# A change to a kernel

A Trainium2 kernel in Tile. Each change is traced through the code before it is run; then its result is given, and at the end why.

## The inputs

From the reference program:

~~~python
D_MODEL = 2048
BATCH = 1
SEQ = 256
DEPTH = 2
SSM_EXPAND = 2
D_INNER = SSM_EXPAND * D_MODEL
SSM_HEAD_DIM = 64
SSM_HEADS = D_INNER // SSM_HEAD_DIM
SSM_GROUPS = 8
SSM_STATE = 128
CONV_WIDTH = 4
CHUNK = 256
GN = SSM_GROUPS * SSM_STATE
CONV_DIM = D_INNER + 2 * GN
IN_PROJ_DIM = D_INNER + CONV_DIM + SSM_HEADS
N_Q_HEADS = 32
N_KV_HEADS = 4
HEAD_DIM = 64
WINDOW = 128
BLOCK = 128
KV_DIM = N_KV_HEADS * HEAD_DIM
D_FF = -(-8 * D_MODEL // (3 * 256)) * 256
N_A_LAYERS = DEPTH // 2
N_B_LAYERS = DEPTH - N_A_LAYERS
EPS = 1e-6
kernel_name = "yoco_ssd_swa_sink_alibi_sandwich"
_drawn_inputs = setup_inputs
def setup_inputs(seed: int = 0) -> dict:
    key = jax.random.key(seed)
    ks = jax.random.split(key, 20)
    f32 = jnp.float32
    nA, nB = N_A_LAYERS, N_B_LAYERS
    def normal(k, shape, scale):
        return jax.random.normal(k, shape, f32) * scale
    x = jax.random.normal(ks[0], (BATCH, SEQ, D_MODEL), f32)
    norm_w = 1.0 + normal(ks[1], (DEPTH, 4, D_MODEL), 0.02)
    ssm_w_in = normal(ks[2], (nA, D_MODEL, IN_PROJ_DIM), D_MODEL ** -0.5)
    ssm_conv_w = normal(ks[3], (nA, CONV_WIDTH, CONV_DIM), CONV_WIDTH ** -0.5)
    ssm_conv_b = normal(ks[4], (nA, CONV_DIM), 0.01)
    dt0 = jnp.exp(jax.random.uniform(ks[5], (nA, SSM_HEADS), f32, np.log(1e-3), np.log(1e-1)))
    ssm_dt_bias = dt0 + jnp.log(-jnp.expm1(-dt0))
    ssm_A_log = jnp.log(jax.random.uniform(ks[6], (nA, SSM_HEADS), f32, 1.0, 16.0))
    ssm_D = 1.0 + normal(ks[7], (nA, SSM_HEADS), 0.02)
    ssm_norm_w = 1.0 + normal(ks[8], (nA, D_INNER), 0.02)
    ssm_w_out = normal(ks[9], (nA, D_INNER, D_MODEL), D_INNER ** -0.5)
    kv_norm_w = 1.0 + normal(ks[10], (D_MODEL,), 0.02)
    w_kv = normal(ks[11], (D_MODEL, 2 * KV_DIM), D_MODEL ** -0.5)
    attn_w_q = normal(ks[12], (nB, D_MODEL, N_Q_HEADS * HEAD_DIM), D_MODEL ** -0.5)
    attn_sinks = normal(ks[13], (nB, N_Q_HEADS), 0.5)
    attn_w_o = normal(ks[14], (nB, N_Q_HEADS * HEAD_DIM, D_MODEL), (N_Q_HEADS * HEAD_DIM) ** -0.5)
    ffn_w_gate = normal(ks[15], (DEPTH, D_MODEL, D_FF), D_MODEL ** -0.5)
    ffn_w_up = normal(ks[16], (DEPTH, D_MODEL, D_FF), D_MODEL ** -0.5)
    ffn_w_down = normal(ks[17], (DEPTH, D_FF, D_MODEL), D_FF ** -0.5)
    return {"x": x, "norm_w": norm_w,
            "ssm_w_in": ssm_w_in, "ssm_conv_w": ssm_conv_w, "ssm_conv_b": ssm_conv_b,
            "ssm_dt_bias": ssm_dt_bias, "ssm_A_log": ssm_A_log, "ssm_D": ssm_D,
            "ssm_norm_w": ssm_norm_w, "ssm_w_out": ssm_w_out,
            "kv_norm_w": kv_norm_w, "w_kv": w_kv,
            "attn_w_q": attn_w_q, "attn_sinks": attn_sinks, "attn_w_o": attn_w_o,
            "ffn_w_gate": ffn_w_gate, "ffn_w_up": ffn_w_up, "ffn_w_down": ffn_w_down}
def setup_inputs(seed=0):
    import zlib
    import numpy as np
    out = dict(_drawn_inputs(seed))
    spreads = {}
    factors = {'ssm_conv_b': 3.985,
     'ssm_D': 4.529,
     'ssm_norm_w': 2.796,
     'kv_norm_w': 4.181,
     'attn_sinks': 6.683}
    for name, (base, spread) in spreads.items():
        noise = np.random.default_rng([zlib.crc32(name.encode()), seed]).standard_normal(out[name].shape)
        drawn = base * np.exp(spread * noise) if base else spread * noise
        out[name] = __import__('jax').numpy.asarray(drawn.astype(out[name].dtype))
    for name, factor in factors.items():
        out[name] = (out[name] * factor).astype(out[name].dtype)
    return out
~~~

## The kernel

This version passes the check below. Parts that the changes do not touch are left out, as marked.

~~~python
from contextlib import ExitStack
import concourse.bass as bass
import concourse.tile as tile
from concourse import mybir
from concourse.masks import make_identity
from concourse._compat import with_exitstack
F32 = mybir.dt.float32
F32R = mybir.dt.float32r
AF = mybir.ActivationFunctionType
ALU = mybir.AluOpType
AX = mybir.AxisListType
P = 128
T = 256
NT = 2
D = 2048
KD = D // P
DI = 4096
NG = 8
FF = 5632
KF = FF // P
EPS = 1e-6
NH = 64
CW = 512
HW = CW // 2
SUB = 2
RAWB = 5
CVB = 4
SPAIRS = 3
def both(*pairs):
    return [(c, i) for i in pairs for c in "AB"]
def pair_order(kts, npairs, lead, each, last_a):
    rest = range(npairs, kts // SUB)
    a_ = [("A", i) for i in rest]
    b_ = [("B", i) for i in rest]
    n = lead + each * npairs
    na = len(a_) - last_a
    subs = a_[:na] + b_[: n - na]
    seq = subs[:lead]
    for i in range(npairs):
        seq += [("M", i)] + subs[lead + each * i : lead + each * (i + 1)]
    return seq + [("E", 0)] + a_[na:] + b_[n - na :]
UNIT = both(3) + [("M", 0)] + both(4) + [("M", 1)] + both(5) + [("M", 2), ("E", 0)] + both(6, 7)
DOWN = [pair_order(KF, 6, 8, 3, 4), pair_order(KF, 8, 2, 2, 4)]
WOUT = [pair_order(DI // P, 3, 13, 3, 2), pair_order(DI // P, 6, 2, 2, 3)]
class Weights:
    def __init__(self, nc, pool, specs, scaled, raw_ahead=RAWB - 1, cv_ahead=CVB - 1):
        self.nc, self.pool, self.specs, self.scaled = nc, pool, specs, scaled
        self.raw_ahead, self.cv_ahead = raw_ahead, cv_ahead
        self.subs, self.first = [], {}
        for i, (key, ap) in enumerate(specs):
            if isinstance(ap, tuple):
                if ap[0] == "b":
                    for part in ("a", "g", "13", "24"):
                        self.subs.append((i, part, SUB, CW, key + part))
                continue
            a = ap.shape[1]
            n = ap.shape[2]
            per = (SUB * CW) // n
            for s in range(0, a, per):
                self.first.setdefault(key, len(self.subs))
                self.subs.append((i, s, per, n, key))
        self.raw = []
        self.cv = []
        self.pin = lambda ins: ins
        self.pos = 0
    def _load(self, upto):
        while len(self.raw) < min(upto, len(self.specs)):
            key, ap = self.specs[len(self.raw)]
            if isinstance(ap, tuple):
                t = self.pool.tile([P, 2, CW], F32, tag="raw", name="raw", bufs=RAWB)
                for k in range(2):
                    self.nc.sync.dma_start(t[:, k : k + 1, :], ap[1 + k])
            else:
                _, a, n = ap.shape
                t = self.pool.tile([P, a, n], F32, tag="raw", name="raw", bufs=RAWB)
                self.nc.sync.dma_start(t[:], ap)
            self.raw.append(t)
    def _mixed(self, i, part):
        ta, tb = self.raw[i - 1], self.raw[i]
        return {"a": lambda: ta[:], "g": lambda: tb[:, 0:1, :], "13": lambda: self.t13[:],
                "24": lambda: self.t24[:]}[part]()
    def _sums(self, i):
        ta, tb = self.raw[i - 1], self.raw[i]
        t13, t24 = [self.spool.tile([P, 2, CW], F32, tag="t%d" % n, name="t%d" % n) for n in (13, 24)]
        self.t13, self.t24 = t13, t24
        for o, p, q in ((t13[:], ta[:], tb[:, 1:2, :].broadcast_to([P, 2, CW])),
                        (t24[:, 0, :], t13[:, 0, :], ta[:, 1, :]),
                        (t24[:, 1, :], t24[:, 0, :], tb[:, 0, :])):
            self.keep(self.nc.vector.tensor_tensor(o, p, q, ALU.add))
    def _convert(self, upto):
        nc = self.nc
        while len(self.cv) < min(upto, len(self.subs)):
            i, s, per, n, key = self.subs[len(self.cv)]
            self._load(i + 1)
            if isinstance(s, str):
                src = self._mixed(i, s)
                per = src.shape[1]
            else:
                src = self.raw[i][:, s : s + per, :]
            hi = self.pool.tile([P, per, n], F32R, tag="whi", name="whi", bufs=CVB)
            lo = self.pool.tile([P, per, n], F32R, tag="wlo", name="wlo", bufs=CVB)
            if key in self.scaled:
                k0 = per * (len(self.cv) - self.first[key])
                for k in range(per):
                    f = self.scaled[key][:, k0 + k : k0 + k + 1]
                    nc.scalar.activation(hi[:, k, :], src[:, k, :], AF.Copy, scale=f)
                    nc.vector.scalar_tensor_tensor(lo[:, k, :], src[:, k, :], f, hi[:, k, :].bitcast(F32),
                                                   ALU.mult, ALU.subtract)
            else:
                self.pin(nc.scalar.copy(hi[:], src))
                self.pin(nc.vector.tensor_tensor(lo[:], src, hi[:].bitcast(F32), ALU.subtract))
            if s == "g":
                self._sums(i)
            self.cv.append((hi, lo))
    def start(self):
        self._load(1 + self.raw_ahead)
    def next(self, key):
        i, s, per, n, k = self.subs[self.pos]
        assert k == key, (k, key)
        self._load(i + 1)
        self._convert(self.pos + 1)
        self._load(i + 1 + self.raw_ahead)
        self._convert(self.pos + 1 + self.cv_ahead)
        r = self.cv[self.pos]
        self.cv[self.pos] = None
        self.pos += 1
        return r[0], r[1], s, per
@with_exitstack
def tile_yoco(ctx: ExitStack, tc: tile.TileContext, a: dict):
# ... lines 130 to 134 left out
    def wap(w, k0, nk, n0, nn):
        return w.rearrange("(kt p) n -> p kt n", p=P)[:, k0 : k0 + nk, n0 : n0 + nn]
    specs = []
    scaled = {}
    def add(key, w, kts, n0, nn=CW):
        nk = SUB * CW // nn
        for k in range(0, kts, nk):
            specs.append((key, wap(w, k, nk, n0, nn)))
    def add2(key, w, kts, n0):
        for i in range(2):
            add("%s_%d" % (key, i), w, kts, n0 + HW * i, HW)
    for half in range(2):
        if half == 0:
            for k in range(0, KD, 4):
                for i in range(2):
                    specs.append(("B0", wap(w_in, k, 4, 8192 + HW * i, HW)))
            specs.append(("dt", wap(w_in, 0, KD, 10240, 64)))
        else:
            add2("B1", w_in, KD, 8192 + CW)
        add2("C%d" % half, w_in, KD, 9216 + CW * half)
# ... lines 155 to 157 left out
    def add_pairs(key, order, *blocks):
        (wa, ca), (wb, cb) = blocks
        for kind, i in order:
            e, o = SUB * i, SUB * i + 1
            if kind == "M":
                specs.append((key + "M", ("a", wap(wa, e, 1, ca, CW), wap(wb, o, 1, cb, CW))))
                specs.append((key + "M", ("b", wap(wa, o, 1, ca, CW), wap(wb, e, 1, cb, CW))))
            elif kind != "E":
                w, c = blocks["AB".index(kind)]
                specs.append((key + kind, wap(w, e, SUB, c, CW)))
    for p in range(2):
        wo = a["ssm_w_out"][0]
        add_pairs("wout_%d" % p, WOUT[p], (wo, 2 * CW * p), (wo, 2 * CW * p + CW))
    def add_ffn(l):
        wg, wu = a["ffn_w_gate"][l], a["ffn_w_up"][l]
        for u in range(FF // CW):
            if u == 0:
                add("gate%d_%d" % (l, u), wg, KD, CW * u)
                add("up%d_%d" % (l, u), wu, KD, CW * u)
                continue
            add_pairs("unit%d_%d" % (l, u), UNIT, (wg, CW * u), (wu, CW * u))
        wd = a["ffn_w_down"][l]
        for p in range(2):
            add_pairs("down%d_%d" % (l, p), DOWN[p], (wd, 2 * CW * p), (wd, 2 * CW * p + CW))
    add_ffn(0)
    add("kv", a["w_kv"], KD, 0)
# ... lines 184 to 188 left out
    cpool = ctx.enter_context(tc.tile_pool(name="cpool", bufs=1))
    wpool = ctx.enter_context(tc.tile_pool(name="wpool", bufs=1))
    xtpool = ctx.enter_context(tc.tile_pool(name="xtpool", bufs=1))
    psum = ctx.enter_context(tc.tile_pool(name="psum", bufs=8, space=bass.MemoryType.PSUM))
    dram = ctx.enter_context(tc.tile_pool(name="dram", bufs=1, space=bass.MemoryType.DRAM))
    W = Weights(nc, wpool, specs, scaled)
    W.keep = tc.keep_in_program_order
    def bank():
        return psum.tile([P, CW], F32, tag="bank", name="bank")
    ident = cpool.tile([P, P], F32, tag="ident", name="ident")
    make_identity(nc, ident[:])
    neghalf = cpool.tile([P, 1], F32, tag="neghalf", name="neghalf")
    nc.gpsimd.memset(neghalf[:], -0.5)
    def rstd_of(pool, parts, n):
        ms = pool.tile([P, 1], F32, tag="ms", name="ms", bufs=4)
        if parts.shape[1] > 1:
            nc.vector.tensor_reduce(ms[:], parts, AX.X, ALU.add)
            nc.vector.tensor_scalar(ms[:], ms[:], 1.0 / n, EPS, ALU.mult, ALU.add)
        else:
            nc.vector.tensor_scalar(ms[:], parts, 1.0 / n, EPS, ALU.mult, ALU.add)
        rs = pool.tile([P, 1], F32, tag="rs", name="rs", bufs=4)
        nc.gpsimd.tensor_tensor(rs[:], ms[:], neghalf[:], ALU.pow)
        return rs
    def new_xt(pool=xtpool):
        xx = pool.tile([P, KD, 2, T], F32R, tag="xx", name="xx")
        return xx[:, :, 0, :], xx[:, :, 1, :], xx
    def split_bank(dh, dl, src):
        nc.scalar.copy(dh, src)
        nc.vector.tensor_tensor(dl, src, dh.bitcast(F32), ALU.subtract)
    def rstd_last(pool, pre, ss):
        ms = pool.tile([P, 1], F32, tag="ms", name="ms", bufs=4)
        nc.vector.tensor_scalar(ms[:], ss, 1.0 / D, pre, ALU.mult, ALU.add)
        rs = pool.tile([P, 1], F32, tag="rs", name="rs", bufs=4)
        nc.gpsimd.tensor_tensor(rs[:], ms[:], neghalf[:], ALU.pow)
        return rs
    def norm_stats(pool, h, t):
        ss = pool.tile([P, 4], F32, tag="ss", name="ss", bufs=4)
        for c in range(4):
            hs = h[:, t, CW * c : CW * (c + 1)]
            junk = pool.tile([P, CW], mybir.dt.bfloat16, tag="junk", name="junk", bufs=1)
            nc.scalar.activation(junk[:], hs, AF.Square, accum_out=ss[:, c : c + 1])
        return rstd_of(pool, ss[:], D)
    def to_xt(src, t, c, g, xt):
        xh, xl, _ = xt
# ... lines 233 to 246 left out
    def load_g(pool, vec, tag):
        g = pool.tile([P, D], F32, tag=tag, name=tag)
        nc.sync.dma_start(g[:], vec.rearrange("(o n) -> o n", o=1).broadcast_to([P, D]))
        return g
    gt = cpool.tile([P, 2, 4, KD], F32, tag="gt", name="gt")
    gkv = cpool.tile([P, KD], F32, tag="gkv", name="gkv")
# ... lines 253 to 255 left out
    ones_pp = cpool.tile([P, P], F32, tag="ones_pp", name="ones_pp")
    nc.gpsimd.memset(ones_pp[:], 1.0)
    def bb_mm(o, wh, wl, xx, kt, kts):
        def both():
            nc.tensor.matmul(o, wh, xx[:, kt, :, :].rearrange("p a t -> p (a t)"), start=(kt == 0),
                             stop=(kt == kts - 1))
        if kt == 0:
            both()
        nc.tensor.matmul(o[:, :T], wl, xx[:, kt, 0, :], start=False, stop=False)
        if kt:
            both()
    def b_form(key, xt, kts, hook=None, pre=None):
        xx = xt[2]
# ... lines 269 to 272 left out
        while k0 < kts:
            if pre is not None and k0:
                pre(k0)
            hi, lo, _, per = W.next(key)
# ... lines 277 to 285 left out
    def fold(o, bk):
        for ct in range(2):
            nc.scalar.copy(o[:, ct, :], bk[ct][:, T:])
            nc.vector.tensor_tensor(o[:, ct, :], bk[ct][:, :T], o[:, ct, :], ALU.add)
    def a_form(key, xt, kts, n0=0, nn=CW, hook=None):
        xh, xl = xt[:2]
        bk = [bank() for _ in range(NT)]
        k0 = 0
        while k0 < kts:
            hi, lo, _, per = W.next(key)
            for kk in range(per):
                a_mm(bk, xh, xl, hi, lo, kk, k0 + kk, kts, n0, nn)
            k0 += per
            if hook is not None:
                hook()
        return bk
    def a_mm(bk, xh, xl, hi, lo, kk, kt, kts, n0, nn, ts=range(NT)):
        for t in ts:
            o = bk[t][:, :nn]
            sh = xh[:, kt, P * t : P * (t + 1)]
            sl = xl[:, kt, P * t : P * (t + 1)]
            wh = hi[:, kk, n0 : n0 + nn]
            wl = lo[:, kk, n0 : n0 + nn]
            nc.tensor.matmul(o, sh, wh, start=(kt == 0), stop=False)
            nc.tensor.matmul(o, sh, wl, start=False, stop=False)
            nc.tensor.matmul(o, sl, wh, start=False, stop=(kt == kts - 1))
    def mixed_x(x, i, o, tmp):
        y = tmp[:, 0, :].rearrange("p (k t) -> p k t", k=2)
        f = tmp[:, 1, :].rearrange("p (n t) -> p n t", n=4)
        ks = slice(SUB * i, SUB * i + 2)
        nc.vector.tensor_tensor(y, x[0][:, ks, :].bitcast(F32), x[1][:, ks, :].bitcast(F32), ALU.add)
        e0, e1, o0, o1 = y[:, 0, :P], y[:, 0, P:], y[:, 1, :P], y[:, 1, P:]
        for n, p, q in ((1, e1, o1), (3, e0, e1), (2, e0, f[:, 1, :]), (0, o0, f[:, 2, :])):
            nc.vector.tensor_tensor(f[:, n, :], p, q, ALU.subtract)
        split_bank(o[:, :, 0, :], o[:, :, 1, :], f)
    class Pairs:
        OUT = ("p2", "p4", "p3", "u1")
        def __init__(self, key, order, x, forms):
            self.key, self.x, self.forms = key, x, forms
            self.bk, self.count = {}, {}
            n = {k: sum(kind == k for kind, _ in order) for k in "ABM"}
            self.total = {"p%d" % i: n["M"] for i in range(1, 8)}
            self.total["u1"] = 0
            for k, names in (("A", ("p2", "p4")), ("B", ("p3", "u1"))):
                for name in names:
                    self.total[name] += SUB * n[k]
        def mm(self, name, s, wh, wl):
            if name not in self.bk:
                self.bk[name] = bank()
            n = self.count[name] = self.count.get(name, 0) + 1
            o = self.bk[name][:]
            nc.tensor.matmul(o, s[0], wh, start=(n == 1), stop=False)
            nc.tensor.matmul(o, s[0], wl, start=False, stop=False)
            nc.tensor.matmul(o, s[1], wh, start=False, stop=(n == self.total[name]))
        def raw(self, kt, t):
            ts = slice(P * t, P * (t + 1))
            return self.x[0][:, kt, ts], self.x[1][:, kt, ts]
        def rest(self, kind, i, hi, lo, ts=range(NT)):
            names = ("p2", "p4") if kind == "A" else ("p3", "u1")
            for n in range(SUB):
                for t in ts:
                    self.mm(names[t], self.raw(SUB * i + n, t), hi[:, n, :], lo[:, n, :])
        def item(self, item, terms):
            kind, i = item
            bk, key = self.bk, self.key
            if kind == "M":
                e, o = SUB * i, SUB * i + 1
                fm = [(f[:, 0, :], f[:, 1, :]) for f in (self.forms(i)[:, n] for n in range(4))]
                for part, prods in (("a", (("p1", self.raw(e, 0)), ("p3", fm[0]))),
                                    ("g", (("p2", self.raw(o, 0)),)),
                                    ("13", (("p5", fm[1]), ("p7", fm[3]))),
                                    ("24", (("p6", fm[2]), ("p4", self.raw(o, 1))))):
                    hi, lo, _, _ = W.next(key + "M" + part)
                    for n, (name, sx) in enumerate(prods):
                        self.mm(name, sx, hi[:, n, :], lo[:, n, :])
            elif kind == "E":
                g0, g1, u0, u1 = terms
                nc.scalar.copy(g0, bk["p1"][:])
                nc.vector.tensor_tensor(u0, bk["p6"][:], g0, ALU.subtract)
                nc.vector.tensor_tensor(g1, bk["p7"][:], u0, ALU.subtract)
                nc.vector.tensor_tensor(u0, bk["p5"][:], u0, ALU.add)
                nc.vector.tensor_tensor(u1, u0, bk["p7"][:], ALU.subtract)
            else:
                hi, lo, _, _ = W.next(key + kind)
                self.rest(kind, i, hi, lo)
    class Stage:
        def __init__(self, key, orders, x):
            self.key, self.orders, self.x = key, orders, x
            self.fx = None
            self.n = 0
            self.pairs(0)
        def pairs(self, p):
            self.pp = Pairs("%s_%d" % (self.key, p), self.orders[p], self.x, lambda i: self.fx[:, i])
        def step(self, item, todo, terms):
            self.pp.item(item, terms)
            if todo and item[0] in "AB":
                f = todo.pop(0)
                if f is not None:
                    f()
        def head(self, n, todo):
            for item in self.orders[0][:n]:
                self.step(item, todo, None)
            self.n = n
        def out(self, c, t):
            return self.pp.bk[Pairs.OUT[2 * c + t]][:]
        def run(self, mix, dp, close, todo, lag):
            fx = self.fx = xtpool.tile([P, 8, 4, 2, P], F32R, tag="xx", name="fx")
            res = dp.tile([P, 2, NT, CW], F32, tag="res", name="res")
            nfx = 0
            def make(i):
                mixed_x(self.x, i, fx[:, i], dp.tile([P, 2, CW], F32, tag="yf", name="yf"))
            def whole(c, t):
                nc.vector.tensor_tensor(self.out(c, t), self.out(c, t), terms[2 * c + t], ALU.add)
            def keep(c):
                for t in range(NT):
                    mix.squares(self.out(c, t), c, t)
                    mix.post(res[:, c, t, :], self.out(c, t), c)
            for p in range(2):
# ... lines 404 to 412 left out
                for n, item in enumerate(order):
# ... lines 414 to 418 left out
                    if item[0] == "E":
                        if p == 0:
                            terms = [res[:, c, t, :] for c in range(2) for t in range(NT)]
                        else:
                            yf = dp.tile([P, 2, CW], F32, tag="yf", name="terms")
# ... lines 424 to 444 left out
            def products(t):
                for (kind, i), (hi, lo, _, _) in held:
                    self.pp.rest(kind, i, hi, lo, ts=(t,))
                with tc.high_priority():
                    whole(1, t)
            mix.last([self.pp.bk[name] for name in Pairs.OUT[2:]], products)
            return mix
    xt = new_xt()
    ipool = tc.tile_pool(name="init", bufs=1, side="right")
# ... lines 454 to 456 left out
    def load_x(c):
        xc = ip.tile([P, NT, CW], F32, tag="x0", name="x0", bufs=4)
        nc.sync.dma_start(xc[:], x.rearrange("(t p) d -> p t d", p=P)[:, :, CW * c : CW * (c + 1)])
        x0.append(xc)
# ... lines 461 to 464 left out
    def warm(n):
        pw = bank()
        for _ in range(n):
            nc.tensor.matmul(pw[:, :P], ones_pp[:], ones_pp[:], start=True, stop=True)
# ... lines 469 to 484 left out
        W.cv_ahead, W.pin = 1, pin
# ... lines 486 to 506 left out
        W.cv_ahead, W.pin = CVB - 1, lambda ins: ins
        return bk
    ss0 = [ip.tile([P, 4], F32, tag="ss0", name="ss0", bufs=2) for _ in range(NT)]
    def first_squares(c):
        for t in range(NT):
            junk = ip.tile([P, CW], mybir.dt.bfloat16, tag="junk", name="junk", bufs=1)
            tc.keep_in_program_order(nc.scalar.activation(junk[:], x0[c][:, t, :], AF.Square,
                                                          accum_out=ss0[t][:, c : c + 1]))
    rr0 = ip.tile([P, T], F32, tag="rr0", name="rr0")
    rs0 = []
    def first_rstd():
        for t in range(NT):
            rs0.append(rstd_of(ip, ss0[t][:], D))
    def first_row():
        pr = bank()
        for t in range(NT):
            dg = ip.tile([P, P], F32, tag="dg0", name="dg0", bufs=2)
            nc.vector.tensor_scalar(dg[:], ident[:], rs0[t][:, 0:1], None, ALU.mult)
            nc.tensor.matmul(pr[:, P * t : P * (t + 1)], ones_pp[:], dg[:], start=True, stop=True)
        nc.vector.tensor_copy(rr0[:], pr[:, :T])
    def renorm(c):
        ks = slice(4 * c, 4 * c + 4)
        y = ip.tile([P, 4, T], F32, tag="x0", name="y0", bufs=4)
        pin(nc.vector.tensor_tensor(y[:], xr[0][:, ks, :].bitcast(F32), xr[1][:, ks, :].bitcast(F32), ALU.add))
        nc.vector.tensor_tensor(y[:], y[:], rr0[:].unsqueeze(1).broadcast_to([P, 4, T]), ALU.mult)
        split_bank(xt[0][:, ks, :], xt[1][:, ks, :], y[:])
    warm(18)
    first = (xr, rr0, first_unit, first_squares, first_rstd, first_row, renorm)
    def open_y():
        nc.sync.dma_start(gkv[:], a["kv_norm_wt"])
        ipool.__exit__(None, None, None)
        yp = tc.tile_pool(name="ypool", bufs=1, side="right")
        pool = yp.__enter__()
        yh = pool.tile([P, DI // P, T], F32R, tag="yh", name="yh")
        yl = pool.tile([P, DI // P, T], F32R, tag="yl", name="yl")
        return yp, yh, yl
    ssd = tc.tile_pool(name="ssd", bufs=1)
# ... lines 544 to 548 left out
    hpool = ctx.enter_context(tc.tile_pool(name="hpool", bufs=1))
    hd = dram.tile([P, NT, D], F32, tag="hd", name="hd")
    h = []
    def open_h():
        pool = tc.tile_pool(name="hres", bufs=1)
        h[:] = [pool, pool.__enter__().tile([P, NT, D], F32, tag="h", name="h")]
        return h[1]
    def spill_h():
        for t in range(NT):
            nc.gpsimd.dma_start(hd[:, t, :], h[1][:, t, :])
        h[0].__exit__(None, None, None)
    def fetch_h(src=None):
        ht = open_h()
        for t in range(NT):
            nc.gpsimd.dma_start(ht[:, t, :], hd[:, t, :] if src is None else src[P * t : P * (t + 1), :])
    class Mix:
        def __init__(self, layer, which):
            self.gpost = load_g(hpool, norm_w[layer, which], "gpost")
            self.ss = [hpool.tile([P, 4], F32, tag="mss%d" % t, name="mss", bufs=2) for t in range(NT)]
            self.banks = [None] * 4
            self.rs = [None, None]
        def squares(self, src, c, t):
            junk = hpool.tile([P, CW], mybir.dt.bfloat16, tag="junk", name="junk", bufs=1)
            nc.scalar.activation(junk[:], src, AF.Square, accum_out=self.ss[t][:, c : c + 1])
        def post(self, o, src, c):
            return nc.vector.tensor_tensor(o, src, self.gpost[:, CW * c : CW * (c + 1)], ALU.mult)
        def done(self, bk, c):
            for t in range(NT):
                self.squares(bk[t][:], c, t)
                self.post(bk[t][:], bk[t][:], c)
            self.banks[c] = bk
        def sums(self):
            self.pre = []
            for t in range(NT):
                p0 = hpool.tile([P, 1], F32, tag="pre%d" % t, name="pre", bufs=2)
                nc.vector.tensor_reduce(p0[:], self.ss[t][:, 0:3], AX.X, ALU.add)
                nc.vector.tensor_scalar(p0[:], p0[:], 1.0 / D, EPS, ALU.mult, ALU.add)
                self.pre.append(p0)
        def last(self, bk, products):
            for t in range(NT):
                products(t)
                with tc.high_priority():
                    self.squares(bk[t][:], 3, t)
                    self.rs[t] = rstd_last(hpool, self.pre[t][:, 0:1], self.ss[t][:, 3:4])
                tc.keep_in_program_order(self.post(bk[t][:], bk[t][:], 3))
            self.banks[3] = bk
    def mix_stage(key, xt, kts, layer, which, hook=None, lag=2):
        xh, xl = xt[:2]
        mix = Mix(layer, which)
        for c in range(3):
            mix.done(a_form("%s%d" % (key, c), xt, kts, hook=hook if c == 0 else None), c)
        mix.sums()
        bk = [bank() for _ in range(NT)]
        nsub = kts // SUB
        held = []
        for s in range(nsub):
            hi, lo, _, per = W.next("%s%d" % (key, 3))
            if s < nsub - lag:
                for kk in range(per):
                    a_mm(bk, xh, xl, hi, lo, kk, SUB * s + kk, kts, 0, CW)
            else:
                held.append((hi, lo, s, per))
        def products(t):
            for hi, lo, s, per in held:
                for kk in range(per):
                    a_mm(bk, xh, xl, hi, lo, kk, SUB * s + kk, kts, 0, CW, ts=(t,))
        mix.last(bk, products)
        return mix
    def add_residual(mix, t, c):
        hs = h[1][:, t, CW * c : CW * (c + 1)]
        nc.vector.scalar_tensor_tensor(hs, mix.banks[c][t][:], mix.rs[t][:, 0:1], hs, ALU.mult, ALU.add)
    def a_first(key, mix, g, xt):
        xh, xl = xt[:2]
        done = [0, 0]
        def update(c, t):
            while done[t] < min(c + 1, 4):
                add_residual(mix, t, done[t])
                done[t] += 1
        def step(c, t):
            with tc.high_priority():
                update(c, t)
                to_xt(h[1][:, t, CW * c : CW * (c + 1)], t, c, g, xt)
                update(c + 1, t)
        bk = []
        def prod(c, t, subs):
            if len(bk) == t:
                bk.append(bank())
            for n, (hi, lo, _, per) in enumerate(subs):
                for kk in range(per):
                    a_mm(bk, xh, xl, hi, lo, kk, 4 * c + SUB * n + kk, KD, 0, CW, ts=(t,))
# ... lines 639 to 650 left out
    def row_factor():
        return [norm_stats(hpool, h[1], t) for t in range(NT)]
    def to_row(pool, rs):
        pr = bank()
        for t in range(NT):
            dg = pool.tile([P, P], F32, tag="dg", name="dg", bufs=1)
            nc.vector.tensor_scalar(dg[:], ident[:], rs[t][:, 0:1], None, ALU.mult)
            nc.tensor.matmul(pr[:, P * t : P * (t + 1)], ones_pp[:], dg[:], start=True, stop=True)
        rr = pool.tile([P, T], F32, tag="rr", name="rr")
        nc.vector.tensor_copy(rr[:], pr[:, :T])
        return rr
    def by_row(o, src, rr):
        nc.vector.tensor_tensor(o.rearrange("p (c t) -> p c t", c=2), src.rearrange("p (c t) -> p c t", c=2),
                                rr[:].unsqueeze(1).broadcast_to([P, 2, T]), ALU.mult)
    def ffn(layer, mix):
        xt = new_xt()
        xh, xl, _ = xt
        with tc.tile_pool(name="ffn%d" % layer, bufs=1, side="right") as fp:
            hid = [fp.tile([P, KF, T], F32R, tag=n, name=n) for n in ("hh", "hl")]
            spool = tc.tile_pool(name="mixed%d" % layer, bufs=1, side="right")
            scr = hpool.tile([P, 2 * NT, CW], F32, tag="gpost", name="scr")
            todo = []
            def hook():
                if todo:
                    f = todo.pop(0)
                    if f is not None:
                        f()
            def store_half(u, t):
                pt = bank()
                for k in range(4):
                    nc.tensor.transpose(pt[:, P * k : P * (k + 1)], scr[:, NT + t, P * k : P * (k + 1)], ident[:])
                ts = slice(P * t, P * (t + 1))
                ks = slice(4 * u, 4 * u + 4)
                split_bank(hid[0][:, ks, ts], hid[1][:, ks, ts], pt[:].rearrange("p (k t) -> p k t", k=4))
            def store(u):
                for t in range(NT):
                    store_half(u, t)
            def unit(u):
                pp = Pairs("unit%d_%d" % (layer, u), UNIT, xt, lambda i: sx[:, i])
                terms = [scr[:, 0, :], scr[:, 1, :], vh[:, 0, :], vh[:, 1, :]]
                stores = []
                for n, item in enumerate(UNIT):
                    pp.item(item, terms)
                    if item[0] == "E":
                        stores = [0, 1]
                    elif stores and item[0] == "B":
                        store_half(u - 1, stores.pop(0))
                for name, part in zip(Pairs.OUT, terms):
                    nc.vector.tensor_tensor(part, pp.bk[name][:], part, ALU.add)
                for t in range(NT):
                    nc.scalar.activation(scr[:, t, :], scr[:, t, :], AF.Silu, scale=rs[t][:, 0:1])
                for t in range(NT):
                    nc.vector.scalar_tensor_tensor(scr[:, NT + t, :], vh[:, t, :], rs[t][:, 0:1], scr[:, t, :],
                                                   ALU.mult, ALU.mult)
            rs = None
            for u in range(FF // CW):
                if u:
                    unit(u)
                    continue
                gb = a_first("gate%d_%d" % (layer, u), mix, gt[:, layer, 2, :], xt)
                rs = row_factor()
                spill_h()
                sp = spool.__enter__()
                W.spool = sp
                sx = sp.tile([P, SPAIRS, 4, 2, P], F32R, tag="sx", name="sx")
                vh = sp.tile([P, 2, CW], F32, tag="vh", name="vh")
                for i in range(SPAIRS):
                    todo += [None, lambda i=i: mixed_x(xt, i, sx[:, i], sp.tile([P, 2, CW], F32, tag="t13", name="yf"))]
                for t in range(NT):
                    nc.scalar.activation(scr[:, t, :], gb[t][:], AF.Silu, scale=rs[t][:, 0:1])
                ub = a_form("up%d_%d" % (layer, u), xt, KD, hook=hook)
                for t in range(NT):
                    nc.vector.scalar_tensor_tensor(scr[:, NT + t, :], ub[t][:], rs[t][:, 0:1], scr[:, t, :],
                                                   ALU.mult, ALU.mult)
            spool.__exit__(None, None, None)
            spool = tc.tile_pool(name="down%d" % layer, bufs=1, side="right")
            W.spool = dp = spool.__enter__()
            todo += [None, lambda: store(FF // CW - 1)]
            def close():
                spool.__exit__(None, None, None)
                fetch_h()
            mix = Stage("down%d" % layer, DOWN, hid).run(Mix(layer, 3), dp, close, todo, 2 if layer == 0 else CVB)
            return mix
    spool = tc.tile_pool(name="wout", bufs=1, side="right")
    W.spool = dp = spool.__enter__()
    def close():
        spool.__exit__(None, None, None)
        fetch_h(x)
    mix = wout.run(Mix(0, 1), dp, close, [], 2)
    ypool.__exit__(None, None, None)
    mix = ffn(0, mix)
    with tc.tile_pool(name="attn", bufs=1, side="right") as ap:
        xt = new_xt()
# ... lines 744 to 749 left out
    for t in range(NT):
        for c in (3, 0, 1, 2):
            cs = slice(CW * c, CW * (c + 1))
            if c == 3 and t == NT - 1:
                tmp = hpool.tile([P, 2 * NT, CW], F32, tag="gpost", name="tmp")[:, 0, :]
                nc.scalar.activation(tmp, mix.banks[c][t][:], AF.Copy, scale=mix.rs[t][:, 0:1])
                nc.gpsimd.tensor_tensor(h[1][:, t, cs], h[1][:, t, cs], tmp, ALU.add)
                nc.scalar.dma_start(out[P * t : P * (t + 1), cs], h[1][:, t, cs])
            else:
                add_residual(mix, t, c)
                nc.sync.dma_start(out[P * t : P * (t + 1), cs], h[1][:, t, cs])
    h[0].__exit__(None, None, None)
def ssd_layer(tc, a, sp, dram, bank, W, xt, open_y, ident, neghalf, b_form, ones_pp, first,
# ... lines 763 to 765 left out
    convw = sp.tile([P, 48, 4], F32, tag="convw", name="convw")
    nc.sync.dma_start(convw[:], a["conv_wt"])
    convb = sp.tile([P, 48], F32, tag="convb", name="convb")
    nc.sync.dma_start(convb[:], a["conv_bt"])
    nw = sp.tile([P, 32], F32, tag="nw", name="nw")
    nc.sync.dma_start(nw[:], a["ssm_norm_wt"])
    dch = sp.tile([P, 32], F32, tag="dch", name="dch")
    nc.sync.dma_start(dch[:], a["ssm_D_ct"])
    dtb = sp.tile([NH, 1], F32, tag="dtb", name="dtb")
    nc.sync.dma_start(dtb[:], a["ssm_dt_bias"].rearrange("o h -> h o"))
    alog = sp.tile([NH, 1], F32, tag="alog", name="alog")
    nc.sync.dma_start(alog[:], a["ssm_A_log"].rearrange("o h -> h o"))
    scr = [sp.tile([NH, 3, T], F32, tag="m", name="scr", bufs=4) for _ in range(3)]
    ecst, ones = scr[0][:, 0, :], scr[0][:, 1, :]
    nc.gpsimd.memset(ecst, 2.718281828459045)
    nc.gpsimd.memset(ones, 1.0)
    cmask = sp.tile([P, 384], F32, tag="cmask", name="cmask")
    nc.gpsimd.memset(cmask[:], 1.0)
    for c0 in (0, 256):
        nc.gpsimd.affine_select(cmask[:, c0 : c0 + P], cmask[:, c0 : c0 + P], [[1, P]],
                                ALU.is_ge, 0.0, base=0, channel_multiplier=-1)
    spots = {"d0": scr[0][:, 2, :], "d1": scr[1][:, 0, :], "d2": scr[1][:, 1, :],
             "d3": scr[1][:, 2, :], "d4": scr[2][:, 0, :]}
    sm = spots.get
    aneg = sp.tile([NH, 1], F32, tag="aneg", name="aneg")
    raw, e, dt, cum = sm("d0"), sm("d2"), sm("d4"), sm("d0")
    cumd = dram.tile([NH, T], F32, tag="cumd", name="cumd")
    cumT = sp.tile([P, NT, NH], F32, tag="cumT", name="cumT")
    dtT = sp.tile([P, NT, NH], F32, tag="dtT", name="dtT")
    def dt_prod():
        dps = bank()
        hi, lo, _, per = W.next("dt")
        for kt in range(KD):
            bb_mm(dps[:NH, :], hi[:, kt, :], lo[:, kt, :], xr[2], kt, KD)
        nc.gpsimd.tensor_tensor(aneg[:], ecst[:, 0:1], alog[:], ALU.pow)
        nc.vector.tensor_scalar(aneg[:], aneg[:], -1.0, None, ALU.mult)
        nc.scalar.copy(raw, dps[:NH, T:])
        nc.vector.tensor_tensor(raw, raw, dps[:NH, :T], ALU.add)
    def dt_exp():
        nc.vector.tensor_tensor(raw, raw, rr0[:NH, :], ALU.mult)
        nc.vector.tensor_scalar(raw, raw, dtb[:, 0:1], None, ALU.add)
        na = sm("d1")
        nc.vector.tensor_scalar(na, raw, -1.0, None, ALU.mult)
        nc.vector.tensor_tensor(na, na, raw, ALU.min)
        tc.keep_in_program_order(nc.gpsimd.tensor_tensor(e, ecst, na, ALU.pow))
    def softplus_cumsum():
        den = sm("d1")
# ... lines 813 to 823 left out
        nc.vector.scalar_tensor_tensor(pl, pl, 1.0, s, ALU.add, ALU.mult)
        nc.vector.tensor_scalar(raw, raw, 0.0, None, ALU.max)
        nc.vector.scalar_tensor_tensor(dt, pl, 2.0, raw, ALU.mult, ALU.add)
        da = sm("d1")
        nc.vector.tensor_scalar(da, dt, aneg[:, 0:1], None, ALU.mult)
        nc.vector.tensor_tensor_scan(cum, ones, da, 0.0, ALU.mult, ALU.add)
        nc.gpsimd.dma_start(cumd[:], cum)
    def dt_tok():
        tp = bank()
        for t in range(NT):
            tr = nc.tensor.transpose(tp[:, NH * t : NH * (t + 1)], cum[:, P * t : P * (t + 1)], ident[:NH, :NH])
            tc.keep_in_program_order(tr)
            nc.tensor.transpose(tp[:, P + NH * t : P + NH * (t + 1)], dt[:, P * t : P * (t + 1)], ident[:NH, :NH])
        nc.vector.tensor_copy(cumT[:].rearrange("p t h -> p (t h)"), tp[:, 0:P])
        nc.vector.tensor_copy(dtT[:].rearrange("p t h -> p (t h)"), tp[:, P : 2 * P])
    def taps(xc, i, ct0, rr=None):
# ... lines 840 to 842 left out
        for c in range(2):
            src = xc[:, 2 * i + c, :]
            acc = sp.tile([P, T], F32, tag="acc", name="acc", bufs=3)
# ... lines 846 to 852 left out
    def new_xc():
        return sp.tile([P, 4, T], F32, tag="xc", name="xc", bufs=3)
    def conv(xin, key, ct0, rr=None, later=None):
        xc = new_xc()
        for i in range(2):
            bk = b_form("%s_%d" % (key, i), xin, KD, hook=hook)
            fold(xc[:, 2 * i : 2 * i + 2, :], bk)
            if later is not None:
                later.append(lambda i=i: taps(xc, i, ct0, rr))
            else:
                taps(xc, i, ct0, rr)
        return xc
    def make_cb(bb, cc, cbs):
        for gi in range(4):
            pc = bank()
            nc.tensor.matmul(pc[:, 0:T], bb[:, gi, 0:P], cc[:, gi, :], start=True, stop=True)
            nc.tensor.matmul(pc[:, T : T + P], bb[:, gi, P:T], cc[:, gi, P:T], start=True, stop=True)
            cb = sp.tile([P, 384], F32, tag="cb%d" % gi, name="cb")
            nc.vector.tensor_tensor(cb[:], pc[:, :384], cmask[:], ALU.mult)
            cbs.append(cb)
    def decay_rows(g, h2):
        crow = sp.tile([P, 2, T], F32, tag="crow", name="crow", bufs=2)
        h0 = 8 * g + 2 * h2
        nc.sync.dma_start(crow[:], cumd[h0 : h0 + 2, :].rearrange("(o h) t -> o h t", o=1)
                          .broadcast_to([P, 2, T]))
        return crow
    def decay(g, h2, crow, cb):
        m = sp.tile([P, 2, 384], F32, tag="m", name="m", bufs=4)
        for q in range(2):
            hd = 8 * g + 2 * h2 + q
            nc.vector.tensor_scalar(m[:, q, 0:T], crow[:, q, :], cumT[:, 0, hd : hd + 1], 0.0,
                                    ALU.subtract, ALU.min)
            nc.vector.tensor_scalar(m[:, q, T:384], crow[:, q, P:T], cumT[:, 1, hd : hd + 1], 0.0,
                                    ALU.subtract, ALU.min)
        nc.scalar.activation(m[:], m[:], AF.Exp)
        nc.vector.tensor_tensor(m[:], m[:], cb[:].unsqueeze(1).broadcast_to([P, 2, 384]), ALU.mult)
        return m
    def x_tok(g, xc):
        xdt = []
        for t in range(NT):
            pt = bank()
            for ct in range(4):
                nc.tensor.transpose(pt[:, P * ct : P * (ct + 1)], xc[:, ct, P * t : P * (t + 1)], ident[:])
            q = sp.tile([P, 8, 64], F32, tag="xdt", name="xdt", bufs=4)
            nc.vector.tensor_tensor(q[:], pt[:].rearrange("p (h c) -> p h c", h=8),
                                    dtT[:, t, 8 * g : 8 * g + 8].unsqueeze(2).broadcast_to([P, 8, 64]), ALU.mult)
            xdt.append(q)
        return xdt
# ... lines 901 to 913 left out
    def y_gate(g, yb, y, zs):
        for ct in range(4):
            nc.vector.scalar_tensor_tensor(y[:, ct, :], y[:, ct, :], dch[:, 4 * g + ct : 4 * g + ct + 1],
                                           yb[ct // 2][:, T * (ct % 2) : T * (ct % 2 + 1)], ALU.mult, ALU.add)
        nc.vector.tensor_tensor(y[:], y[:], zs[:], ALU.mult)
        nc.scalar.activation(zs[:], y[:], AF.Square)
        nc.gpsimd.tensor_tensor(zs[:, 0:2, :], zs[:, 0:2, :], zs[:, 2:4, :], ALU.add)
        nc.gpsimd.tensor_tensor(zs[:, 0, :], zs[:, 0, :], zs[:, 1, :], ALU.add)
    def y_rstd(zs):
        pr = bank()
        for t in range(NT):
            nc.tensor.matmul(pr[:, t : t + 1], zs[:, 0, P * t : P * (t + 1)], ones_pp[:, 0:1], start=True, stop=True)
        ms = sp.tile([P, NT], F32, tag="yms", name="yms", bufs=2)
        nc.vector.tensor_scalar(ms[:], pr[:, 0:NT], 1.0 / 512, EPS, ALU.mult, ALU.add)
        rs = sp.tile([P, NT], F32, tag="yrs", name="yrs", bufs=2)
        nc.gpsimd.tensor_tensor(rs[:], ms[:], neghalf[:, 0:1].broadcast_to([P, NT]), ALU.pow)
        dg = sp.tile([P, NT, P], F32, tag="ydg", name="ydg", bufs=1)
        for t in range(NT):
            nc.vector.tensor_scalar(dg[:, t, :], ident[:], rs[:, t : t + 1], None, ALU.mult)
        return dg
    def y_store(g, y, dg, yh, yl):
        pr = bank()
        nc.tensor.matmul(pr[:, 0:T], ones_pp[:], dg[:].rearrange("p t c -> p (t c)"), start=True, stop=True)
        for ct in range(4):
            nc.vector.scalar_tensor_tensor(y[:, ct, :], y[:, ct, :], nw[:, 4 * g + ct : 4 * g + ct + 1],
                                           pr[:, 0:T], ALU.mult, ALU.mult)
        dh = yh[:, 4 * g : 4 * g + 4, :]
        nc.scalar.copy(dh, y[:])
        nc.vector.tensor_tensor(yl[:, 4 * g : 4 * g + 4, :], y[:], dh.bitcast(F32), ALU.subtract)
    queue = []
    def hook():
        if queue:
            f = queue.pop(0)
            if f is not None:
                f()
    cbs = []
    prev = None
    for g in range(NG):
# ... lines 952 to 980 left out
        def ahead(g, h2, rows):
            if h2 < 4:
                rows.append(decay_rows(g, h2))
        def d0(g=g, rows=rows):
            ahead(g, 0, rows)
            ahead(g, 1, rows)
        def dk(h2, g=g, st=st, cbs=cbs, rows=rows):
            st["m"].append(decay(g, h2, rows[h2], cbs[g % 4]))
            ahead(g, h2 + 2, rows)
# ... lines 990 to 993 left out
        zs = sp.tile([P, 4, T], F32, tag="z", name="z", bufs=2)
# ... lines 995 to 1003 left out
        def s1(g=g, xc=xc, st=st):
            st["x"] = x_tok(g, xc)
        def s2(st=st):
            st["y"] = y_prod(st["m"], st["x"])
        def s3(g=g, st=st, xc=xc, zs=zs):
            y_gate(g, st["y"], xc, zs)
        def s4(st=st, zs=zs):
            st["dg"] = y_rstd(zs)
        def s5(g=g, st=st, xc=xc):
            y_store(g, xc, st["dg"], yh, yl)
# ... lines 1014 to 1018 left out
def attention(tc, a, ap, bank, W, xt, ident, b_form, split_bank, kvb, rs, rr, by_row, fold):
    nc = tc.nc
    HQ = 32
    BIG = 1.0e30
    dm = ap.tile([P, 384], F32, tag="dm", name="dm")
# ... lines 1024 to 1028 left out
    sk = ap.tile([P, HQ], F32, tag="sk", name="sk")
    nc.sync.dma_start(sk[:], a["attn_sinks"].broadcast_to([P, HQ]))
    nsk = ap.tile([P, HQ], F32, tag="nsk", name="nsk")
    nc.vector.tensor_scalar(nsk[:], sk[:], -1.0, None, ALU.mult)
    kd = ap.tile([P, 4, T], F32, tag="kd", name="kd")
    v = ap.tile([P, NT, T], F32, tag="v", name="v")
    kk = ap.tile([P, NT, 4, 2, 64], F32, tag="kk", name="kk")
# ... lines 1036 to 1040 left out
    def k_rows():
        for t in range(NT):
            pt = bank()
            for j in range(4):
                nc.tensor.transpose(pt[:, P * j : P * (j + 1)],
                                    kk[:, t, j, :, :].rearrange("p a c -> p (a c)"), ident[:])
            nc.vector.tensor_copy(kd[:, :, P * t : P * (t + 1)], pt[:].rearrange("p (j t) -> p j t", j=4))
    oh = ap.tile([P, KD, T], F32R, tag="oh", name="oh")
    ol = ap.tile([P, KD, T], F32R, tag="ol", name="ol")
    def scores(j, i, qt, st):
# ... lines 1051 to 1057 left out
        lg = ap.tile([P, 2, 384], F32, tag="lg", name="lg", bufs=4)
        mx = ap.tile([P, 2, 3], F32, tag="mx", name="mx", bufs=3)
# ... lines 1060 to 1066 left out
        nm = ap.tile([P, 2, 2], F32, tag="nm", name="nm", bufs=3)
        nc.vector.scalar_tensor_tensor(nm[:], mx[:, :, 0:2], -0.125, nskb, ALU.mult, ALU.min)
        es = ap.tile([P, 2, 2], F32, tag="es", name="es", bufs=3)
        nc.vector.tensor_tensor(es[:], nm[:], skb, ALU.add)
        dn = ap.tile([P, 2, 2], F32, tag="dn", name="dn", bufs=3)
# ... lines 1072 to 1082 left out
    def pv_rows(i, st):
        lg = st[i]
        pt = ap.tile([P, 2, 384], F32, tag="pt", name="pt", bufs=3)
        for q in range(2):
            pp = bank()
            for b in range(3):
                nc.tensor.transpose(pp[:, P * b : P * (b + 1)], lg[:, q, P * b : P * (b + 1)], ident[:])
            nc.scalar.copy(pt[:, q, :], pp[:, :384])
        return pt
# ... lines 1092 to 1107 left out
    def pv(j, i, st):
        if st is not None:
            pt = pv_rows(i, st)
        if ready:
            pv_prod(*ready.pop())
        if st is not None:
            ready.append((j, i, st, pt))
    queue = [lambda: None, k_rows]
    def hook():
        if queue:
            queue.pop(0)()
    lag = [lambda: None, lambda: None]
    for j in range(4):
        qt = ap.tile([P, 4, T], F32, tag="qt", name="qt", bufs=2)
# ... lines 1122 to 1127 left out
        def sc(i, j=j, st=st, qt=qt):
            return lambda: scores(j, i, qt, st)
        def pf(i, j=j, st=st):
            return lambda: pv(j, i, st)
# ... lines 1132 to 1136 left out
    def hook2():
        hook()
        hook()
    return (oh, ol), hook2
_INS = ["x", "norm_w", "ssm_w_in", "ssm_dt_bias", "ssm_A_log", "ssm_w_out",
        "w_kv", "attn_w_q", "attn_sinks", "attn_w_o", "ffn_w_gate", "ffn_w_up", "ffn_w_down"]
def kernel(**inputs):
# ... lines 1144 to 1149 left out
    data = {n: _np.ascontiguousarray(inputs[n]) for n in _INS}
# ... lines 1151 to 1160 left out
    for name, arr in data.items():
        arrays[f"in_{name}_dram"] = arr
        args[name] = nc.dram_tensor(f"in_{name}_dram", arr.shape, _mybir.dt.from_np(arr.dtype),
                                    kind="ExternalInput").ap()
    args["out"] = nc.dram_tensor("out_0_dram", (1, T, D), F32, kind="ExternalOutput").ap()
# ... lines 1166 to 1170 left out
~~~

## The check

Each version is built for the chip and then run in the instruction-level simulator with its race detector on. The run must end, and the outputs must be finite and agree with the reference within bounds. A version can fail by a data race, a semaphore race, a deadlock, NaN or inf, wrong values, a read of memory that it has not written, or a refusal by the build. The simulator fills memory that was never written with NaN and refuses most reads of bytes that still belong to an earlier tile. Tile gives a tile its slot at its first write; tiles of one tag take their slots in the order in which the code first writes them, while other ready work may be reordered; a deadlock over slots is found when the kernel is built. The race detector takes semaphore waits and drains, with what follows from them, as order. Queue order serves between TensorE's matmuls and transposes, except in the row-tile case below; on another engine it does not order a compute instruction's write after an earlier compute instruction's read, whatever the distance. It also counts as data races, when nothing orders them, two engines on one PSUM bank and 32-partition quadrant, reads included; two matmuls from different row tiles of one tiling mode into one bank and quadrant; and two Pool instructions in which different Q7 cores both read or both write the same 16 partitions, the cores being counted from each operand's start partition. A wait on an engine's compute instruction covers its earlier compute instructions. Most reads of SBUF or PSUM bytes last written under another tensor's name are refused, padding included.

## Change 1, to the kernel above

~~~diff
--- before.py
+++ after.py
@@ -25,7 +25,7 @@
 SUB = 2
 RAWB = 5
 CVB = 4
-SPAIRS = 3
+SPAIRS = 4
 def both(*pairs):
     return [(c, i) for i in pairs for c in "AB"]
 def pair_order(kts, npairs, lead, each, last_a):
@@ -39,7 +39,7 @@
     for i in range(npairs):
         seq += [("M", i)] + subs[lead + each * i : lead + each * (i + 1)]
     return seq + [("E", 0)] + a_[na:] + b_[n - na :]
-UNIT = both(3) + [("M", 0)] + both(4) + [("M", 1)] + both(5) + [("M", 2), ("E", 0)] + both(6, 7)
+UNIT = both(4) + [("M", 0)] + both(5) + [("M", 1), ("A", 6), ("M", 2), ("B", 6), ("M", 3), ("E", 0)] + both(7)
 DOWN = [pair_order(KF, 6, 8, 3, 4), pair_order(KF, 8, 2, 2, 4)]
 WOUT = [pair_order(DI // P, 3, 13, 3, 2), pair_order(DI // P, 6, 2, 2, 3)]
 class Weights:
@@ -60,6 +60,8 @@
                 self.first.setdefault(key, len(self.subs))
                 self.subs.append((i, s, per, n, key))
         self.raw = []
+        self.by_dma = set()
+        self.t13s = []
         self.cv = []
         self.pin = lambda ins: ins
         self.pos = 0
@@ -70,6 +72,8 @@
                 t = self.pool.tile([P, 2, CW], F32, tag="raw", name="raw", bufs=RAWB)
                 for k in range(2):
                     self.nc.sync.dma_start(t[:, k : k + 1, :], ap[1 + k])
+                if ap[0] == "b" and key in self.by_dma:
+                    self._first_sums(len(self.raw))
             else:
                 _, a, n = ap.shape
                 t = self.pool.tile([P, a, n], F32, tag="raw", name="raw", bufs=RAWB)
@@ -79,13 +83,23 @@
         ta, tb = self.raw[i - 1], self.raw[i]
         return {"a": lambda: ta[:], "g": lambda: tb[:, 0:1, :], "13": lambda: self.t13[:],
                 "24": lambda: self.t24[:]}[part]()
+    def _first_sums(self, i):
+        (_, ge, uo), (_, _, ue) = self.specs[i - 1][1], self.specs[i][1]
+        t13 = self.spool.tile([P, 2, CW], F32, tag="t13", name="t13")
+        for k, ap in enumerate((ge, uo)):
+            self.nc.gpsimd.dma_start(t13[:, k : k + 1, :], ap)
+        self.nc.gpsimd.dma_start(t13[:], ue.broadcast_to([P, 2, CW]), accum_op=ALU.add)
+        self.t13s.append(t13)
     def _sums(self, i):
         ta, tb = self.raw[i - 1], self.raw[i]
-        t13, t24 = [self.spool.tile([P, 2, CW], F32, tag="t%d" % n, name="t%d" % n) for n in (13, 24)]
+        if self.specs[i][0] in self.by_dma:
+            t13 = self.t13s.pop(0)
+        else:
+            t13 = self.spool.tile([P, 2, CW], F32, tag="t13", name="t13")
+            self.keep(self.nc.vector.tensor_tensor(t13[:], ta[:], tb[:, 1:2, :].broadcast_to([P, 2, CW]), ALU.add))
+        t24 = self.spool.tile([P, 2, CW], F32, tag="t24", name="t24")
         self.t13, self.t24 = t13, t24
-        for o, p, q in ((t13[:], ta[:], tb[:, 1:2, :].broadcast_to([P, 2, CW])),
-                        (t24[:, 0, :], t13[:, 0, :], ta[:, 1, :]),
-                        (t24[:, 1, :], t24[:, 0, :], tb[:, 0, :])):
+        for o, p, q in ((t24[:, 0, :], t13[:, 0, :], ta[:, 1, :]), (t24[:, 1, :], t24[:, 0, :], tb[:, 0, :])):
             self.keep(self.nc.vector.tensor_tensor(o, p, q, ALU.add))
     def _convert(self, upto):
         nc = self.nc
@@ -193,6 +207,7 @@
     dram = ctx.enter_context(tc.tile_pool(name="dram", bufs=1, space=bass.MemoryType.DRAM))
     W = Weights(nc, wpool, specs, scaled)
     W.keep = tc.keep_in_program_order
+    W.by_dma = {"unit%d_%dM" % (l, u) for l in range(2) for u in range(1, FF // CW)}
     def bank():
         return psum.tile([P, CW], F32, tag="bank", name="bank")
     ident = cpool.tile([P, P], F32, tag="ident", name="ident")
@@ -686,7 +701,7 @@
                 for t in range(NT):
                     store_half(u, t)
             def unit(u):
-                pp = Pairs("unit%d_%d" % (layer, u), UNIT, xt, lambda i: sx[:, i])
+                pp = Pairs("unit%d_%d" % (layer, u), UNIT, xt, lambda i: sxs[i])
                 terms = [scr[:, 0, :], scr[:, 1, :], vh[:, 0, :], vh[:, 1, :]]
                 stores = []
                 for n, item in enumerate(UNIT):
@@ -712,10 +727,13 @@
                 spill_h()
                 sp = spool.__enter__()
                 W.spool = sp
-                sx = sp.tile([P, SPAIRS, 4, 2, P], F32R, tag="sx", name="sx")
+                sx = sp.tile([P, SPAIRS - 1, 4, 2, P], F32R, tag="sx", name="sx")
+                sxs = [sx[:, i] for i in range(SPAIRS - 1)]
+                sxs.append(hid[0][:, KF - 4 : KF, :].rearrange("p k t -> p (k t)")
+                           .rearrange("p (a n t) -> p n a t", a=2, n=4))
                 vh = sp.tile([P, 2, CW], F32, tag="vh", name="vh")
                 for i in range(SPAIRS):
-                    todo += [None, lambda i=i: mixed_x(xt, i, sx[:, i], sp.tile([P, 2, CW], F32, tag="t13", name="yf"))]
+                    todo += [None, lambda i=i: mixed_x(xt, i, sxs[i], sp.tile([P, 2, CW], F32, tag="t24", name="yf"))]
                 for t in range(NT):
                     nc.scalar.activation(scr[:, t, :], gb[t][:], AF.Silu, scale=rs[t][:, 0:1])
                 ub = a_form("up%d_%d" % (layer, u), xt, KD, hook=hook)
~~~

### Trace

1. The diff, hunk by hunk.
 - `SPAIRS = 4`: one more mixed pair per unit.
 - `UNIT`: a new item order. This list drives `add_pairs` specs, `Pairs` counts and the loop in `unit`.
 - `by_dma`, `t13s`: new host-side fields.
 - `_load`: calls `_first_sums` when a "b" spec of a listed key is loaded.
 - `_first_sums`: allocates `t13` in `self.spool`, with two GpSimd DMAs and one accumulating DMA.
 - `_sums`: takes `t13` from the list; `t24` is still made on VectorE.
 - `W.by_dma`: keys `unit{l}_{u}M`, u = 1..10.
 - `unit`: forms come from `sxs[i]`.
 - `sx` keeps three entries. The fourth form is a view of `hid[0][:, 40:44, :]`, and the mixing scratch moves from tag `t13` to `t24`.

2. `UNIT` expanded. `both(4)` gives A4, B4. The whole list is A4 B4 M0 A5 B5 M1 A6 M2 B6 M3 E A7 B7. KD = 16 makes eight pairs: 0..3 mixed, and 4..7 once each as A and B. Products: `p2` has 4 + 2·4 = 12 accumulations, and `p1`, `p5`, `p6`, `p7` have 4 each, all finished before E. `total` is counted from the same list, so start and stop flags agree. Coverage closes.

3. Does `_first_sums` compute the old value? The old t13 was `ta + broadcast(tb[:, 1])`. The "a" spec is ("a", wa e, wb o) and the "b" spec is ("b", wa o, wb e). So `ge, uo` are ta's halves and `ue` is tb[1]. The DMAs write ge and uo, then add ue to both. The accumulate is issued from GpSimd, which the Trainium skill's DMA page requires for accumulation. It also warns that an accumulate needs a wait on the earlier write of the same bytes; these three name the same tile, so Tile's write tracking supplies that wait. The source repeats, the destination does not. Value closes.

4. Can the single `t13` slot jam? Specs of a unit: A4 0, B4 1, M0 2-3, A5 4, B5 5, M1 6-7, A6 8, M2 9-10, B6 11, M3 12-13, A7 14, B7 15. `next` loads up to i+5 specs.
 - First trip: up0's last `next` (j = 7) loads specs through M0b, after `W.spool = sp`. Gate's last load reaches only up0's fourth spec, so no DMA sum precedes the pool.
 - M1b (index 7) is loaded at sub M0a (i = 3, bound 8). The `next` for B4 already converted three ahead: M0a, M0g with `_sums`, and M0 13. All readers of M0's t13 are therefore issued earlier.
 - M2b is loaded at M1a (i = 7, bound 12), after B5's `next` converted M1's 13.
 - M3b is loaded at M2a (i = 10, bound 15), after A6's `next` converted M2's 13.
 - The next unit's M0b comes at B7 (i = 15, bound 20), long after M3.
 Each new t13 follows the last reader of the old one in code; the list never needs two live tiles. No slot cycle here.

5. Fourth form's view: [P, 4, 256] flattens to 1024, then a=2, n=4, t=128, permuted to [P, 4, 2, 128]. `mixed_x` writes `o[:, :, 0, :]` and `o[:, :, 1, :]`, each [P, 4, 128]; `forms(i)[:, n]` gives [2, 128]. Shapes match `sx[:, i]`, and F32R is kept. Is it overwritten too early? `store_half(u-1)` in units reaches at most index 9, i.e. k-tiles 36..39. Tiles 40..43 are written by `store(10)`, placed in `todo` after all units, and Tile orders that write after the units' reads. Closes.

6. Do all four `mixed_x` calls run? `todo` gets 4·2 = 8 entries; up0 has KD/2 = 8 specs and hooks eight times. The last entry runs at the eighth hook, before unit 1. Closes. Scratch under `t24` has the old [P, 2, CW] size, so space does not grow.

7. E now stands nearer the end, so the items behind it need a look. In `unit`:
 `if item[0] == "E": stores = [0, 1]`
 `elif stores and item[0] == "B": store_half(u - 1, stores.pop(0))`
 The diff leaves these lines unchanged. Old list after E: A6 B6 A7 B7, two B items, so halves 0 and 1. New list after E: A7, B7. At A7 nothing happens; at B7 `store_half(u - 1, 0)` runs; then the loop ends with `stores == [1]`. B4, B5 and B6 come while `stores` is still empty.

8. Is half 1 stored anywhere else? Trip u = 1: hid k-tiles 0..3, columns 0..127 are written; columns 128..255 are not. Then `scr[:, NT + 1, :]` is overwritten by this unit's closing `scalar_tensor_tensor`. Middle trip u = 5: k-tiles 16..19, columns 0..127 only. Last trip u = 10: k-tiles 36..39, columns 0..127 only. `stores` is rebuilt at each call, so no leftover carries over. After the loop `todo += [None, lambda: store(FF // CW - 1)]` writes both halves of unit 10 alone, k-tiles 40..43. Other writers of `hid` in the printed lines: only the `sxs` view, also 40..43. Thus `hh` and `hl`, k-tiles 0..39, columns 128..255 have no writer.

9. Are they read? `Stage("down...", DOWN, hid)` passes hid as x. Its A and B items call `rest`, with `self.raw(SUB * i + n, t)` for t = 0, 1, giving `x[0][:, kt, 128:256]`. DOWN[0] has six mixed pairs and leads with eight A items from pair 6, so kt = 12 and t = 1 is read by the stationary load straight away. `mixed_x` also reads full rows of pairs 0..5. Parts of `run` are left out, but any coverage of the 22 pairs meets these bytes. They are either untouched or hold an earlier pool's data such as `yh`.

10. Weighing. The missing second half is certain on every schedule, and layer 0's down projection is the first consumer. Nothing before it (DMA sums, slot order, form view) showed a fault. The build has no printed reason to object, since the tile itself has writers. The forecast is a refused read of bytes of `hh`/`hl` never written under that name; if the bytes were merely NaN, NaN would follow, but the read itself comes first.

Verdict before the run: it reads memory that it has not written, or goes out of bounds (chance of passing: 3 in 100).

### Result

The version read memory that it had not written, or went out of bounds.

~~~text
RuntimeError: Attempt to read data for sbuf tensor hh_6676 (id: 1000) accessed memory that's potentially conflicting with
  - terms_6512 (line 438, id: 969)
~~~

## Trying a fix

Steps 7 to 9 found this fault: `hh_6676` is the `hh` tile of `hid`, whose second token half lacks a writer, and `terms_6512` is the earlier owner of its bytes. A repair can give both halves a storing item after E; accepting A7 keeps the new `UNIT` order.

~~~diff
--- before.py
+++ after.py
@@ -709,5 +709,5 @@
                     if item[0] == "E":
                         stores = [0, 1]
-                    elif stores and item[0] == "B":
+                    elif stores and item[0] in "AB":
                         store_half(u - 1, stores.pop(0))
                 for name, part in zip(Pairs.OUT, terms):
~~~

After E the items are A7 and B7, so they store halves 0 and 1 before the closing writes to `scr`, and units 1 to 10 fill k-tiles 0 to 39. E has released the banks of p1, p5, p6 and p7, so two transpose banks fit. The remaining risk is a fault first visible in the down stage or in layer 1, such as in the DMA sums or the borrowed view; both orders recount cleanly. Chance of passing: 88 in 100.

The patched version passed the check.

The pass confirms that A7 and B7 together drain `stores`; the patched version was not run on a chip. The patch cures the fault and gives up no part of the change. "second token half lacks a writer" is too wide: `store(FF // CW - 1)` writes both halves of k-tiles 40 to 43, so only k-tiles 0 to 39 lacked it. The printed lines show no second place to mend.

## Why change 1 failed

The deciding rule comes from the code: `stores = [0, 1]` leaves two halves, so two draining items must follow E within the same call of `unit`. Before the change, B6 and B7 both stood after E and met the test for B. The check's refusal of bytes of an earlier tile supplies the message. By the code a chip would be harmed too: stale numbers would enter the down products (not run).

The trace in hindsight. Steps 7 and 8 decided it, and they hold.

Step 9 gave `yh` as an example of the old data; the message names `terms`, a tile of the `wout` pool, for the read it reports. That step partly rests on left-out lines of `run`, though the printed `DOWN` and `rest` already reach pair 6, t = 1.

The failing run settles nothing about layer 1 beyond its build. The patched version's pass settles the open doubts in steps 3 to 6 for the simulator: the accumulating DMA's order, the single `t13` slot, and the fourth form placed in `hid[0]`. No run tested those hunks alone.

To carry over. When a change reorders an item list, check each unchanged loop that does side work on some items of it: count the items that trigger the work after its start and compare with the pieces waiting.
